# A change to a kernel

A Trainium2 kernel in raw Bass. Each change is traced through the code before it is run; then its result is given, and at the end why.

## The inputs

From the reference program:

~~~python
D_MODEL = 1024
BATCH = 1
SEQ = 2048
DEPTH = 1
DEC_BATCH = 8
DEC_SEQ = 8
PAST_LEN = 16384
PAGE_SIZE = 128
N_MIXERS = 2
SSM_WIDTH = D_MODEL // 2
SSM_GROUP = 16
SSM_GROUPS = SSM_WIDTH // SSM_GROUP
SSM_STATE = 64
SGU_WIDTH = D_MODEL
SGU_HEADS = 8
SGU_HEAD_DIM = SGU_WIDTH // SGU_HEADS
CHUNK = 128
N_EXPERT_GROUPS = 4
EXPERTS_PER_GROUP = 4
N_EXPERTS = N_EXPERT_GROUPS * EXPERTS_PER_GROUP
TOP_K = 2
D_EXPERT = D_MODEL // 4
EPS = 1e-6
kernel_name = "hybrid_s5_sgu_hmoe_step"
_drawn_inputs = setup_inputs
def setup_inputs(seed: int = 0) -> dict:
    key = jax.random.key(seed)
    ks = jax.random.split(key, 32)
    f32 = jnp.float32
    n = jnp.arange(SSM_STATE, dtype=f32)
    return {
        "x_prompt": _normal(ks[0], (BATCH, SEQ, D_MODEL), 1.0),
        "x_sample": _normal(ks[1], (DEC_BATCH, DEC_SEQ, D_MODEL), 1.0),
        "state_ssm_re": _normal(ks[2], (DEC_BATCH, SSM_GROUPS, SSM_STATE), 0.1),
        "state_ssm_im": _normal(ks[3], (DEC_BATCH, SSM_GROUPS, SSM_STATE), 0.1),
        "norm_mix": 1.0 + _normal(ks[4], (DEPTH, D_MODEL), 0.05),
        "norm_ffn": 1.0 + _normal(ks[5], (DEPTH, D_MODEL), 0.05),
        "norm_final": 1.0 + _normal(ks[6], (D_MODEL,), 0.05),
        "ssm_w_in": _normal(ks[7], (D_MODEL, SSM_WIDTH), D_MODEL ** -0.5),
        "ssm_lambda_re": -0.5 + _normal(ks[8], (SSM_GROUPS, SSM_STATE), 0.01),
        "ssm_lambda_im": math.pi * n[None, :] + _normal(ks[9], (SSM_GROUPS, SSM_STATE), 0.01),
        "ssm_log_step": jax.random.uniform(ks[10], (SSM_GROUPS,), f32, math.log(1e-3), math.log(1e-1)),
        "ssm_b_re": _normal(ks[11], (SSM_GROUPS, SSM_STATE, SSM_GROUP), (2 * SSM_GROUP) ** -0.5),
        "ssm_b_im": _normal(ks[12], (SSM_GROUPS, SSM_STATE, SSM_GROUP), (2 * SSM_GROUP) ** -0.5),
        "ssm_c_re": _normal(ks[13], (SSM_GROUPS, SSM_GROUP, SSM_STATE), (2 * SSM_STATE) ** -0.5),
        "ssm_c_im": _normal(ks[14], (SSM_GROUPS, SSM_GROUP, SSM_STATE), (2 * SSM_STATE) ** -0.5),
        "ssm_d": 1.0 + _normal(ks[15], (SSM_GROUPS, SSM_GROUP), 0.1),
        "ssm_w_out": _normal(ks[16], (SSM_WIDTH, 2 * D_MODEL), SSM_WIDTH ** -0.5),
        "sgu_w_in": _normal(ks[17], (D_MODEL, 2 * SGU_WIDTH), D_MODEL ** -0.5),
        "sgu_norm_g": 1.0 + _normal(ks[18], (SGU_WIDTH,), 0.05),
        "sgu_norm_b": _normal(ks[19], (SGU_WIDTH,), 0.02),
        "sgu_w_s": _normal(ks[20], (SGU_HEADS, CHUNK, CHUNK), CHUNK ** -0.5),
        "sgu_b_s": 1.0 + _normal(ks[21], (SGU_HEADS, CHUNK), 0.1),
        "sgu_w_out": _normal(ks[22], (SGU_WIDTH, D_MODEL), SGU_WIDTH ** -0.5),
        "moe_router_group": _normal(ks[23], (DEPTH, D_MODEL, N_EXPERT_GROUPS), D_MODEL ** -0.5),
        "moe_router_expert": _normal(ks[24], (DEPTH, D_MODEL, N_EXPERTS), D_MODEL ** -0.5),
        "moe_w_gate": _normal(ks[25], (DEPTH, N_EXPERTS, D_MODEL, D_EXPERT), D_MODEL ** -0.5),
        "moe_w_up": _normal(ks[26], (DEPTH, N_EXPERTS, D_MODEL, D_EXPERT), D_MODEL ** -0.5),
        "moe_w_down": _normal(ks[27], (DEPTH, N_EXPERTS, D_EXPERT, D_MODEL), D_EXPERT ** -0.5),
    }
def setup_inputs(seed=0):
    import zlib
    import numpy as np
    out = dict(_drawn_inputs(seed))
    spreads = {}
    factors = {}
    for name, (base, spread) in spreads.items():
        noise = np.random.default_rng([zlib.crc32(name.encode()), seed]).standard_normal(out[name].shape)
        drawn = base * np.exp(spread * noise) if base else spread * noise
        out[name] = jnp.asarray(drawn.astype(out[name].dtype))
    for name, factor in factors.items():
        out[name] = (out[name] * factor).astype(out[name].dtype)
    return out
~~~

## The kernel

This version passes the check below. Parts that the changes do not touch are left out, as marked.

~~~python
from contextlib import ExitStack
import concourse.bass as bass
from concourse import mybir
F32 = mybir.dt.float32
I32 = mybir.dt.int32
U32 = mybir.dt.uint32
F32R = mybir.dt.float32r
ALU = mybir.AluOpType
ACT = mybir.ActivationFunctionType
AX = mybir.AxisListType.X
ds = bass.ds
P = 128
D = 1024
SEQ, DECB, DECS = 2048, 8, 8
L = 8
NCH = DECB + SEQ // L
NP_CH = SEQ // L
NT = NCH * L
KD = D // P
W = 512
G, GC, ST = 32, 16, 64
PR = G // 2
CB = W // P
TT = -(-NT // P)
TF = NT // P
LAST = NT - TF * P
NG, NEG, NE = 4, 4, 16
DE = 256
SLOTS = (2 * NT + NE * (P - 1)) // P
EPS = 1e-6
INV_2PI = 0.15915494309189535
ROUND = 12582912.0
PI_HI, PI_MID, PI_LO = 6.28125, 0.0019350051879882812, 3.0199159819e-07
PI_IN = 3.1415925
RSQRT_SEED = 1597463007.0
EW = KD * 2 * DE + (DE // P) * D
CUTS, UP_CUTS = 3, 2
CW = EW // CUTS
FULL = 2 * NT // P
C_EXP, C_AT, C_NEXT, C_USED = (i * SLOTS for i in range(4))
SKIP = 1
NF = 4
def hybrid_kernel(nc, x_rows, x_cols, s0, par, b_in, c_in, d_in, gmix, gffn, gfin, w_in, w_out, w_route,
                  w_gu, w_dn, y_out, st_out):
    uD = nc.dram_tensor("u_by_step", (L, P, CB, NCH), F32, kind="Internal").ap()
    yD = nc.dram_tensor("y_by_block", (CB, P, 8, NCH), F32, kind="Internal").ap()
    x2D = nc.dram_tensor("x_sums", (NT + P, D), F32, kind="Internal").ap()
    xnD = nc.dram_tensor("x_normed", (NT, D), F32, kind="Internal").ap()
    outer = ExitStack()
    with outer:
        scope = [outer]
        def sb(name, shape, dt=F32):
            return scope[0].enter_context(nc.sbuf_tensor(name, shape, dt))
        def sem(name):
            return outer.enter_context(nc.semaphore(name))
        def cut(ap, n):
            return ap[0:n]
        pbig = outer.enter_context(nc.psum_tensor("pbig", [P, 8, 512], F32))
        ident = sb("ident", [P, P])
# ... lines 60 to 67 left out
        cw_of = sb("cw_of", [P, SLOTS])
        ctrl = sb("ctrl", [1, 3 * SLOTS + 1], I32)
        epsc = sb("epsc", [P, 1])
        umix = ExitStack()
        scope[0] = umix
        U = sb("U", [P, G, NCH])
        FO = sb("FO", [P, 2, PR, DECB + 1])
        mix = ExitStack()
        scope[0] = mix
        PAR = sb("PAR", [P, 3, PR])
        s0_sb = sb("s0_sb", [P, 2, PR, DECB])
        BC = sb("BC", [P, 4, PR, GC])
# ... lines 80 to 82 left out
        PW = sb("PW", [P, 3, L + 1, PR])
        PH = sb("PH", [P, 2, 8, PR])
        tq = sb("tq", [P, 4, PR * 4])
        BB = sb("BB", [P, 2, PR, GC])
        WT = sb("WT", [P, 2, PR, NP_CH])
        E = sb("E", [P, 2, PR, L * GC])
        CL = sb("CL", [P, 2, PR, (L + 1) * GC])
        T = sb("T", [P, G, L * GC])
# ... lines 91 to 106 left out
        ES = [sb(f"ES{b}", [P, 2, P]) for b in range(2)]
        NS = [sb(f"NS{b}", [P, 2, P]) for b in range(2)]
        TS = [sb(f"TS{b}", [P, 2, P]) for b in range(2)]
        MZ = [sb(f"MZ{b}", [P, 2, 2, P]) for b in range(2)]
# ... lines 111 to 144 left out
        EE = sb("EE", [P, TT, NG, NEG])
# ... lines 146 to 179 left out
        WR = sb("WR", [P, 2 * EW])
        WH = sb("WH", [P, 2 * EW], F32R)
        WL = sb("WL", [P, 2 * EW], F32R)
# ... lines 183 to 190 left out
        names = """par_in win_in con_in c_g1 c_pool dch w_scaled act_small pws_ready pool_chain tabs_ready
            x_in0 x_in1 sq_done red_done ss_done var_done std_done um_done u_evac u_stored u_in
            k_done k_evac t_in t_zero tr_done mz_done v_done cp_done sp_done y_done yp_done gelu_done fo_done
            y_stored y_in dchb mz_zero st_stored
            wout_in w2_hi w2_lo ys_done ys_hi ys_lo a_done sig_done x2_done xn_done xr_in0 xr_in1 x2_st0 x2_st1 xn_st0 xn_st1 xt_done xt_evac rl_done rl_evac ssq_done dchc
            dchd dche exp_d cnt_done one_hot_done tbl_done ctl_done d_iota d_ready exp_in
            gat0 gat1 xgt_done xgt_evac xgt_lo gu_done h_done sl_done ht_done ht_evac hi_split lo_split dn_done dn_evac wts
acc_done spare_set f_in0 f_in1 f_in2 f_in3 f_sq f_out f_st0 f_st1 f_st2 f_st3 dchf f_std""".split()
        S = {n: sem(n) for n in names}
        block = outer.enter_context(nc.Block())
        def steps(eng, n, step):
            step(0, 0)
            step(1, 1)
            with eng.Fori(1, n // 2) as i:
                step(2 * i, 0)
                step(2 * i + 1, 1)
        def early(t, n=2):
            return isinstance(t, int) and t < n
        class Chain:
            def __init__(self, eng, s):
                self.eng, self.s, self.n = eng, s, 0
            def __call__(self, ins):
                self.n += 1
                ins.then_inc(self.s, 1)
                self.eng.wait_ge(self.s, self.n)
        @block.sync
        def _(sp):
            for dst_, src in ((PAR[:, :, :], par), (s0_sb[:, :, :, :], s0), (BC[:, :, :, :], b_in),
                              (d_sb[:, :], d_in), (gm_sb[:, :], gmix)):
                sp.dma_start(dst_, src).then_inc(S["par_in"], 16)
            sp.dma_start(w1[:, :, :], w_in).then_inc(S["win_in"], 16)
            for j in range(2):
                sp.dma_start(xT[j][:, :, :], x_cols[j]).then_inc(S[f"x_in{j}"], 16)
            sp.dma_start(gf_b[:, :], gffn.partition_broadcast(P)).then_inc(S["con_in"], 16)
            sp.dma_start(gl_b[:, :], gfin.partition_broadcast(P)).then_inc(S["con_in"], 16)
            sp.dma_start(wr_sb[:, :, :], w_route).then_inc(S["con_in"], 16)
            for j in range(L):
# ... lines 228 to 256 left out
            def c_load(t, b, rows=P):
                if not early(t):
                    sp.wait_ge(S["x2_done"], t - 1)
                sp.dma_start(cut(xr[b], rows)[:, :], x_rows[ds(t * P, rows), :]).then_inc(S[f"xr_in{b}"], 16)
            def c_store(t, b, rows=P):
                sp.wait_ge(S["x2_done"], t + 1)
                sp.dma_start(x2D[ds(t * P, rows), :], cut(x2[b], rows)[:, :]).then_inc(S[f"x2_st{b}"], 16)
                sp.wait_ge(S["xn_done"], t + 1)
                sp.dma_start(xnD[ds(t * P, rows), :], cut(xn[b], rows)[:, :]).then_inc(S[f"xn_st{b}"], 16)
# ... lines 266 to 271 left out
            c_load(3, 1)
            with sp.Fori(1, TF // 2 - 1) as i:
                c_store(2 * i, 0)
                c_load(2 * i + 2, 0)
# ... lines 276 to 279 left out
            c_store(TF - 1, 1)
            c_store(TF, 0, LAST)
            sp.wait_ge(S["ctl_done"], 1)
            for e in range(NE):
                if e >= 1:
                    sp.wait_ge(S["wts"], 32 * e)
                if e >= 2:
                    sp.wait_ge(S["lo_split"], CUTS * (e - 1))
                at = e % 2 * EW
                sp.dma_start(WR[:, at:at + KD * 2 * DE], w_gu[e]).then_inc(S["wts"], 16)
                sp.dma_start(WR[:, at + KD * 2 * DE:at + EW], w_dn[e]).then_inc(S["wts"], 16)
            def f_load(t, b, rows=P):
                sp.dma_start(cut(fx[b], rows)[:, :], x2D[ds(t * P, rows), :]).then_inc(S[f"f_in{b}"], 16)
            def f_store(t, b, rows=P):
                sp.wait_ge(S["f_out"], t + 1)
                sp.dma_start(y_out[ds(t * P, rows), :], cut(fo[b], rows)[:, :]).then_inc(S[f"f_st{b}"], 16)
            used = sp.value_load(ctrl[0:1, C_USED:C_USED + 1], min_val=FULL, max_val=SLOTS)
            sp.wait_ge(S["acc_done"], used * 16)
            sp.wait_ge(S["dn_evac"], SLOTS)
            for b in range(NF):
                f_load(b, b)
            with sp.Fori(0, TF // NF - 1) as i:
                for b in range(NF):
                    f_store(NF * i + b, b)
                    f_load(NF * i + (b + NF), b)
            f_store(TF - NF, 0)
            f_load(TF, 0, LAST)
            for b in range(1, NF):
                f_store(TF - NF + b, b)
            f_store(TF, 0, LAST)
            for b in range(NF):
                sp.wait_ge(S[f"f_st{b}"], 16 * (TF // NF + (b == 0)))
        @block.gpsimd
        def _(pool):
            ch = Chain(pool, S["pool_chain"])
            ch(pool.memset(ident[:, :], 0.0))
            ch(pool.affine_select(out=ident[:, :], in_=ident[:, :], compare_op=ALU.not_equal, fill=1.0, base=0,
# ... lines 317 to 324 left out
            def cmul(ore, oim, are, aim, bre, bim, ta, tb):
                ch(pool.tensor_tensor(ta, are, bre, ALU.mult))
                ch(pool.tensor_tensor(ore, aim, bim, ALU.mult))
                ch(pool.tensor_tensor(ore, ta, ore, ALU.subtract))
                ch(pool.tensor_tensor(ta, are, bim, ALU.mult))
                ch(pool.tensor_tensor(oim, aim, bre, ALU.mult))
                ch(pool.tensor_tensor(oim, ta, oim, ALU.add))
            def v4(ap):
                return ap.rearrange("p r (d c) -> p r d c", c=GC)
            def t4(n, m):
                return p1[:, 0:n * m * GC].rearrange("p (r d c) -> p r d c", d=m, c=GC)
            def over_c(ap, m):
                return ap.rearrange("p d r -> p r d").unsqueeze(3).to_broadcast([P, PR, m, GC])
            def over_d(ap, m):
                return ap.unsqueeze(2).to_broadcast([P, PR, m, GC])
            m = L + 1
            cre, cim = over_d(BC[:, 2, :, :], m), over_d(BC[:, 3, :, :], m)
# ... lines 342 to 377 left out
            def b_copy(r, b):
                if not early(r):
                    pool.wait_ge(S["tr_done"], r - 1)
                pool.tensor_copy(ES[b][:, :, :], E[:, :, ds(r, 1), :].rearrange("p a o k -> p a (o k)")).then_inc(S["cp_done"], 1)
                if not early(r):
                    pool.wait_ge(S["y_done"], 2 * r - 2)
                pool.tensor_copy(NS[b][:, :, :], CL[:, :, ds(r, 1), GC:(L + 1) * GC].rearrange("p a o k -> p a (o k)")).then_inc(S["cp_done"], 1)
                pool.tensor_copy(TS[b][:, :, :], T[:, ds(2 * r, 2), :]).then_inc(S["cp_done"], 1)
                pool.tensor_copy(Sp[b][:, :, 0:DECB], s0_sb[:, :, ds(r, 1), :].rearrange("p a o k -> p a (o k)")).then_inc(S["cp_done"], 1)
# ... lines 387 to 389 left out
            def c_copy(t, b, rows=P):
                if not early(t):
                    pool.wait_ge(S["ys_lo"], t - 1)
                pool.tensor_copy(ys[b][:, :, 0:rows], yflat[:, :, ds(t * P, rows)]).then_inc(S["ys_done"], 1)
# ... lines 394 to 398 left out
            for b in range(2):
                pool.wait_ge(S[f"xn_st{b}"], 16 * (TF // 2 + 1 - b))
                pool.wait_ge(S[f"x2_st{b}"], 16 * (TF // 2 + 1 - b))
            pool.iota(iot[:, :], [[1, P]], base=0, channel_multiplier=0, allow_small_or_imprecise_dtypes=True).then_inc(S["d_iota"], 1)
            pool.iota(tokid[:, :], [[P, TT]], base=1, channel_multiplier=1, allow_small_or_imprecise_dtypes=True).then_inc(S["d_iota"], 1)
            pool.iota(spare[:, :], [[0, 1]], base=NT + 1, channel_multiplier=1, allow_small_or_imprecise_dtypes=True).then_inc(S["d_iota"], 1)
            pool.iota(desc[:, :], [[-1, 4]], base=4, channel_multiplier=0, allow_small_or_imprecise_dtypes=True).then_inc(S["d_iota"], 1)
            pool.wait_ge(S["ctl_done"], 1)
            def gather(t):
                if t >= 2:
                    pool.wait_ge(S["xgt_done"], 2 * t - 2)
                pool.indirect_dma_start(xg[t % 2][:, :], None, xnD,
                                        bass.IndirectOffsetOnAxis(ap=token_of[:, t:t + 1], axis=0)).then_inc(S[f"gat{t % 2}"], 16)
            def scatter(t):
                pool.wait_ge(S["dn_evac"], t + 1)
                if t >= 1:
                    pool.wait_ge(S["acc_done"], 16 * t)
                pool.indirect_dma_start(x2D, bass.IndirectOffsetOnAxis(ap=sum_of[:, t:t + 1], axis=0), yo[t % 2][:, :], None,
                                        compute_op=ALU.add).then_inc(S["acc_done"], 16)
            def if_used(transfer, t):
                if t < FULL:
                    transfer(t)
                else:
                    with pool.If(pool.value_load(ctrl[0:1, C_AT + t:C_AT + t + 1], min_val=0, max_val=EW) != SKIP):
                        transfer(t)
            pool.wait_ge(S["spare_set"], 16)
            for t in range(SLOTS + 4):
                if t < SLOTS:
                    if_used(gather, t)
                if t >= 4:
                    if_used(scatter, t - 4)
        @block.scalar
        def _(act):
            act.wait_ge(S["par_in"], 80)
            act.activation(sm[:, 0, :], PAR[:, 2, :], ACT.Exp).then_inc(S["act_small"], 1)
            act.wait_ge(S["dch"], 2)
            act.activation(sm[:, 3, :], sm[:, 1, :], ACT.Exp).then_inc(S["act_small"], 1)
            act.activation(sm[:, 4, :], sm[:, 1, :], ACT.Exp, scale=float(L)).then_inc(S["act_small"], 1)
            act.wait_ge(S["c_g1"], 1)
            act.activation(sm[:, 8, :], sm[:, 6, :], ACT.Sin).then_inc(S["act_small"], 1)
            act.activation(sm[:, 9, :], sm[:, 7, :], ACT.Sin).then_inc(S["act_small"], 1)
            def a_step(j, b):
                i = j // 2 if isinstance(j, int) else None
                act.wait_ge(S[f"x_in{b}"], 8 * (j - b) + 16)
                if not (isinstance(j, int) and j == 0):
                    act.wait_ge(S["red_done"], j)
                act.activation(sq[:, :, :], xT[b][:, :, :], ACT.Square).then_inc(S["sq_done"], 1)
                act.wait_ge(S["var_done"], j + 1)
                act.activation(std[b][:, :], rst[b][:, :], ACT.Sqrt).then_inc(S["std_done"], 1)
# ... lines 448 to 458 left out
            def b_mz(r, b):
                act.wait_ge(S["tr_done"], r + 1)
                if not early(r):
                    act.wait_ge(S["v_done"], r - 1)
                tr = pbig[:, 4, 0:2 * P].rearrange("p (a m) -> p a m", a=2)
                act.activation(MZ[b][:, 0, :, 0:ST], tr[:, :, 0:ST], ACT.Copy).then_inc(S["mz_done"], 1)
                act.activation(MZ[b][:, 1, :, ST:P], tr[:, :, ST:P], ACT.Copy).then_inc(S["mz_done"], 1)
            def b_gelu(r):
                for g in range(2):
                    act.wait_ge(S["yp_done"], 2 * r + g + 1)
                    act.activation(U[:, ds(2 * r + g, 1), :].rearrange("p o k -> p (o k)"), yt[g][:, :],
                                   ACT.Gelu_apprx_tanh).then_inc(S["gelu_done"], 1)
# ... lines 471 to 475 left out
            b_gelu(1)
            with act.Fori(1, PR // 2 - 1) as i:
                b_mz(2 * i + 2, 0)
                b_gelu(2 * i)
# ... lines 480 to 490 left out
            def c_y_hi(t, b, rows=P):
                act.wait_ge(S["ys_done"], t + 1)
                if not early(t):
                    act.wait_ge(S["a_done"], 4 * t - 4)
                act.activation(ysH[b][:, :, 0:rows], ys[b][:, :, 0:rows], ACT.Copy).then_inc(S["ys_hi"], 1)
            def c_gate(t, b, rows=P):
                if not early(t, 1):
                    act.wait_ge(S["x2_done"], t)
                for n in range(2):
                    act.wait_ge(S["a_done"], 4 * t + 3 + n)
                    act.activation(sg[0:rows, n * 512:(n + 1) * 512], pbig[0:rows, 2 + n, :], ACT.Sigmoid).then_inc(S["sig_done"], 1)
                act.wait_ge(S["x2_done"], t + 1)
                act.activation(junk[0:rows, :], x2[b][0:rows, :], ACT.Square, accum_out=ssq[0:rows, ds(t, 1)]).then_inc(S["ssq_done"], 1)
            def c_turned(t, rows=P):
                for n in range(2):
                    act.wait_ge(S["xt_done"], 2 * t + n + 1)
                    if n == 0 and not early(t, 1):
                        act.wait_ge(S["rl_done"], t)
                    act.activation(xnT[:, 4 * n:4 * n + 4, 0:rows],
                                   pbig[:, 4 + n, :].rearrange("p (a m) -> p a m", a=4)[:, :, 0:rows], ACT.Copy).then_inc(S["xt_evac"], 1)
            def c_routed(t, rows=P):
                act.wait_ge(S["rl_done"], t + 1)
                act.activation(logit[0:rows, ds(t, 1), :].rearrange("p o k -> p (o k)"), pbig[0:rows, 6, 0:20], ACT.Copy).then_inc(S["rl_evac"], 1)
# ... lines 514 to 518 left out
            c_turned(0)
            with act.Fori(1, TF // 2 - 1) as i:
                c_y_hi(2 * i + 1, 1)
                c_gate(2 * i, 0)
# ... lines 523 to 541 left out
            c_routed(TF, LAST)
            act.wait_ge(S["exp_in"], 1)
            act.activation(R3[1][:, :, :], R3[0][:, :, :], ACT.Exp).then_inc(S["exp_d"], 1)
            act.wait_ge(S["exp_in"], 2)
            act.activation(R1[5][:, :], R1[4][:, :], ACT.Exp).then_inc(S["exp_d"], 1)
            act.wait_ge(S["ctl_done"], 1)
            def e_x(s, b):
                if not early(s):
                    act.wait_ge(S["gu_done"], s - 1)
                for n in range(2):
                    act.wait_ge(S["xgt_done"], 2 * s + n + 1)
                    act.activation(xgH[b][:, 4 * n:4 * n + 4, :], pbig[:, 4 + n, :].rearrange("p (a m) -> p a m", a=4), ACT.Copy).then_inc(S["xgt_evac"], 1)
            def e_silu(s, b):
                act.wait_ge(S["gu_done"], s + 1)
                if not early(s, 1):
                    act.wait_ge(S["h_done"], s)
                act.activation(sl[:, :], pbig[:, 6, 0:DE], ACT.Silu).then_inc(S["sl_done"], 1)
            def e_y(s, b, maybe=False):
                act.wait_ge(S["dn_done"], s + 2)
                if maybe:
                    with act.If(act.value_load(ctrl[0:1, ds(C_AT + s, 1)], min_val=0, max_val=EW) != SKIP):
                        e_y_out(s, b)
                    with act.Else():
                        act.wait_ge(S["dn_evac"], s)
                        act.nop().then_inc(S["dn_evac"], 1)
                else:
                    e_y_out(s, b)
            def e_y_out(s, b):
                if not early(s):
                    act.wait_ge(S["acc_done"], 16 * s - 16)
                act.wait_ge(S["ctl_done"], 1)
                act.activation(yo[b][:, :].rearrange("p (a m) -> p a m", a=2), pbig[:, 0:2, :], ACT.Copy,
                               scale=cw_of[:, ds(s, 1)]).then_inc(S["dn_evac"], 1)
            def e_word(s):
                return act.value_load(ctrl[0:1, ds(C_NEXT + s, 1)], min_val=0, max_val=EW)
            def e_split(s, to, part):
                with act.If(to != SKIP):
                    if part == 0:
                        e = act.value_load(ctrl[0:1, ds(C_EXP + s, 1)], min_val=0, max_val=NE - 1)
                        act.wait_ge(S["wts"], e * 32 + 64)
                    if not early(s, 1):
                        act.wait_ge(S["dn_done"] if part else S["gu_done"], s + part)
                    act.wait_ge(S["ctl_done"], 1)
                    for c in (range(UP_CUTS), range(UP_CUTS, CUTS))[part]:
                        act.activation(WH[:, ds(to + c * CW, CW)], WR[:, ds(to + c * CW, CW)], ACT.Copy).then_inc(S["hi_split"], 1)
            act.wait_ge(S["wts"], 32)
            for c in range(CUTS):
                act.activation(WH[:, c * CW:(c + 1) * CW], WR[:, c * CW:(c + 1) * CW], ACT.Copy).then_inc(S["hi_split"], 1)
            def e_act(s, b, to, ahead=True, last=False, maybe=False):
                then = None
                if not last:
                    e_split(s, to, 0)
                e_silu(s, b)
                if not last:
                    e_x(s + 1, 1 - b)
                    if ahead:
                        then = e_word(s + 1)
                if not early(s, 1):
                    e_y(s - 1, 1 - b, maybe)
                if not last:
                    e_split(s, to, 1)
                return then
            e_x(0, 0)
            to = e_act(0, 0, e_word(0))
            e_act(1, 1, to, ahead=False)
            for lo, hi, maybe in ((0, FULL // 4, False), (FULL // 4, SLOTS // 4 - 1, True)):
                with act.Fori(lo, hi) as i:
                    to = e_word(4 * i + 2)
                    for n in range(2, 6):
                        to = e_act(4 * i + n, n % 2, to, ahead=n < 5, maybe=maybe)
            e_act(SLOTS - 2, 0, e_word(SLOTS - 2), ahead=False, maybe=True)
            e_act(SLOTS - 1, 1, None, last=True, maybe=True)
            e_y(SLOTS - 1, 1, True)
            def f_norm(t, b, rows=P):
                act.wait_ge(S[f"f_in{b}"], 16 * (t // NF) + 16 if isinstance(t, int) else 4 * (t - b) + 16)
                act.activation(fj[0:rows, :], fx[b][0:rows, :], ACT.Square, accum_out=fss[0:rows, b:b + 1]).then_inc(S["f_sq"], 1)
                act.wait_ge(S["f_sq"], t + 1)
                if not early(t, NF):
                    act.wait_ge(S["f_out"], t - NF + 1)
                act.activation(fnv[0:rows, 0, b:b + 1], fss[0:rows, b:b + 1], ACT.Sqrt, scale=1.0 / D,
                               bias=epsc[0:rows, 0:1]).then_inc(S["f_std"], 1)
            for b in range(NF):
                f_norm(b, b)
            with act.Fori(1, TF // NF) as i:
                for b in range(NF):
                    f_norm(NF * i + b, b)
            f_norm(TF, 0, LAST)
        @block.tensor
        def _(pe):
            pe.wait_ge(S["w_scaled"], KD)
            pe.wait_ge(S["c_pool"], 1)
            for j in range(L):
                b = j % 2
                pe.wait_ge(S[f"x_in{b}"], 16 * (j // 2 + 1))
                for cb in range(CB):
# ... lines 637 to 642 left out
                    if cb == 0:
                        pe.wait_ge(S["red_done"], j + 1)
                        pe.matmul(pbig[:, 4 + b, 0:NCH], ones[:, :], red[b][:, :], start=True, stop=True).then_inc(S["ss_done"], 1)
            pe.wait_ge(S["tabs_ready"], 1)
            pe.wait_ge(S["u_evac"], CB * L)
# ... lines 648 to 673 left out
            def b_out(r, b):
                pe.wait_ge(S["cp_done"], 4 * r + 4)
                pe.wait_ge(S["sp_done"], r + 1)
                for g in range(2):
                    if not early(r, 1):
                        pe.wait_ge(S["yp_done"], 2 * r - 1 + g)
                    h = g * ST
                    out = pbig[:, 5 + g, 0:NCH]
                    pe.matmul(out, TS[b][:, g, :], U[:, ds(2 * r + g, 1), :].rearrange("p o k -> p (o k)"), start=True, stop=False)
                    pe.matmul(out, NS[b][h:h + ST, 0, :], Sp[b][h:h + ST, 0, 0:NCH], start=False, stop=False)
                    pe.matmul(out, NS[b][h:h + ST, 1, :], Sp[b][h:h + ST, 1, 0:NCH], start=False, stop=True).then_inc(S["y_done"], 1)
            b_state(0, 0)
            b_state(1, 1)
# ... lines 687 to 689 left out
            b_state(3, 1)
            with pe.Fori(1, PR // 2 - 1) as i:
                b_out(2 * i, 0)
                b_state(2 * i + 2, 0)
# ... lines 694 to 699 left out
            def c_proj(t, b, ns, rows=P):
                if 2 in ns:
                    pe.wait_ge(S["ys_lo"], t + 1)
                for n in ns:
                    if early(t, 1):
                        pe.wait_ge(S["w2_lo"], 2 * ((2, 3, 0, 1).index(n) + 1))
                    if not early(t, 1):
                        pe.wait_ge(S["sig_done" if n >= 2 else "x2_done"], 2 * t - 3 + n if n >= 2 else t)
                    for k in range(CB):
                        c = slice(n * 512, (n + 1) * 512)
                        pe.matmul(pbig[0:rows, n, :], ysH[b][:, k, 0:rows], w2H[:, k, c], start=(k == 0), stop=False)
                        pe.matmul(pbig[0:rows, n, :], ysH[b][:, k, 0:rows], w2L[:, k, c], start=False, stop=False)
                        mm = pe.matmul(pbig[0:rows, n, :], ysL[b][:, k, 0:rows], w2H[:, k, c], start=False, stop=(k == CB - 1))
                    mm.then_inc(S["a_done"], 1)
            def c_turn(t, b, rows=P):
                pe.wait_ge(S["xn_done"], t + 1)
                for n in range(2):
                    if not early(t, 1):
                        pe.wait_ge(S["xt_evac"], 2 * t - 1 + n)
                    for k in range(4):
                        mm = pe.transpose(pbig[:, 4 + n, k * P:k * P + rows], xn[b][0:rows, (4 * n + k) * P:(4 * n + k + 1) * P],
                                          ident[0:rows, 0:rows])
                    mm.then_inc(S["xt_done"], 1)
            def c_logit(t, rows=P):
                pe.wait_ge(S["xt_evac"], 2 * t + 2)
                if not early(t, 1):
                    pe.wait_ge(S["rl_evac"], t)
                for k in range(KD):
                    mm = pe.matmul(pbig[0:rows, 6, 0:20], xnT[:, k, 0:rows], wr_sb[:, k, :], start=(k == 0), stop=(k == KD - 1))
                mm.then_inc(S["rl_done"], 1)
            def c_step(t, b, rows=P, prev=2):
                c_proj(t, b, (2, 3), rows)
                if prev > 1:
                    c_logit(t - 2)
                c_proj(t, b, (0, 1), rows)
                if prev > 0:
                    c_turn(t - 1, 1 - b)
            c_step(0, 0, prev=0)
            c_step(1, 1, prev=1)
            with pe.Fori(1, TF // 2) as i:
                c_step(2 * i, 0)
                c_step(2 * i + 1, 1)
# ... lines 742 to 745 left out
            pe.wait_ge(S["d_ready"], 1)
            pe.matmul(pbig[:, 0, 0:TT * NE], upper[:, :], EE[:, :, :, :].rearrange("p t g e -> p (t g e)"), start=True, stop=True)
            pe.matmul(pbig[:, 1, 0:TT * NE], ones[:, :], EE[:, :, :, :].rearrange("p t g e -> p (t g e)"), start=True, stop=True).then_inc(S["cnt_done"], 1)
            for n in range(2 * TT):
                pe.wait_ge(S["one_hot_done"], n + 1)
                mm = pe.matmul(pbig[:, 2, 0:2 * SLOTS], oh_lo[n % 4][:, :], oh_hi[n % 4][:, :, :].rearrange("p a s -> p (a s)"), start=(n == 0), stop=(n == 2 * TT - 1))
                mm.then_inc(S["tbl_done"], 1)
            pe.wait_ge(S["ctl_done"], 1)
            pe.nop().then_inc(S["dn_done"], 1)
            def e_turn(s, b, at=None):
                if at is None:
                    e_turn_rows(s, b)
                else:
                    with pe.If(at != SKIP):
                        e_turn_rows(s, b)
                    with pe.Else():
                        pe.wait_ge(S["xgt_lo"], 2 * s)
                        pe.nop().then_inc(S["xgt_done"], 2)
            def e_turn_rows(s, b):
                pe.wait_ge(S[f"gat{b}"], 8 * (s - b) + 16)
                for n in range(2):
                    if not early(s, 1):
                        pe.wait_ge(S["xgt_evac"], 2 * s - 1 + n)
                        pe.wait_ge(S["xgt_lo"], 2 * s - 1 + n)
                    for k in range(4):
                        mm = pe.transpose(pbig[:, 4 + n, k * P:(k + 1) * P], xg[b][:, (4 * n + k) * P:(4 * n + k + 1) * P], ident[:, :])
                    mm.then_inc(S["xgt_done"], 1)
            def e_up(s, b, off, e, maybe):
                pe.wait_ge(S["xgt_evac"], 2 * s + 2)
                if not early(s, 1):
                    pe.wait_ge(S["h_done"], s)
                pe.wait_ge(S["lo_split"], e * CUTS + UP_CUTS)
                pe.wait_ge(S["ctl_done"], 1)
                if maybe:
                    with pe.If(off != SKIP):
                        e_up_products(s, b, off)
                    with pe.Else():
                        pe.nop().then_inc(S["gu_done"], 1)
                else:
                    e_up_products(s, b, off)
            def e_up_products(s, b, off):
                for k in range(KD):
                    w = ds(off + k * 2 * DE, 2 * DE)
                    pe.matmul(pbig[:, 6, :], xgH[b][:, k, :], WH[:, w], start=(k == 0), stop=False)
                    pe.matmul(pbig[:, 6, :], xgH[b][:, k, :], WL[:, w], start=False, stop=False)
                pe.wait_ge(S["xgt_lo"], 2 * s + 2)
                for k in range(KD):
                    mm = pe.matmul(pbig[:, 6, :], xgL[b][:, k, :], WH[:, ds(off + k * 2 * DE, 2 * DE)], start=False, stop=(k == KD - 1))
                mm.then_inc(S["gu_done"], 1)
            def e_hturn(s, b):
                pe.wait_ge(S["h_done"], s + 1)
                if not early(s, 1):
                    pe.wait_ge(S["ht_evac"], s)
                for k in range(2):
                    mm = pe.transpose(pbig[:, 7, k * P:(k + 1) * P], hh[b][:, k * P:(k + 1) * P], ident[:, :])
                mm.then_inc(S["ht_done"], 1)
            def e_down(s, b, off, e, maybe):
                pe.wait_ge(S["ht_evac"], s + 1)
                if not early(s, 1):
                    pe.wait_ge(S["dn_evac"], s)
                pe.wait_ge(S["lo_split"], e * CUTS + CUTS)
                pe.wait_ge(S["ctl_done"], 1)
                if maybe:
                    with pe.If(off != SKIP):
                        e_down_products(s, b, off)
                    with pe.Else():
                        pe.nop().then_inc(S["dn_done"], 1)
                else:
                    e_down_products(s, b, off)
            def e_down_products(s, b, off):
                for n in range(2):
                    for k in range(2):
                        w = ds(off + (KD * 2 * DE + k * D + n * 512), 512)
                        pe.matmul(pbig[:, n, :], hTH[b][:, k, :], WH[:, w], start=(k == 0), stop=False)
                        pe.matmul(pbig[:, n, :], hTH[b][:, k, :], WL[:, w], start=False, stop=False)
                        mm = pe.matmul(pbig[:, n, :], hTL[b][:, k, :], WH[:, w], start=False, stop=(k == 1))
                mm.then_inc(S["dn_done"], 1)
            def words(s):
                return (pe.value_load(ctrl[0:1, ds(C_AT + s, 1)], min_val=0, max_val=EW),
                        pe.value_load(ctrl[0:1, ds(C_EXP + s, 1)], min_val=0, max_val=NE - 1))
            def e_step(s, b, before, last=False, maybe=False):
                now = words(s)
                if before:
                    e_hturn(s - 1, 1 - b)
                e_up(s, b, *now, maybe)
                if not last:
                    e_turn(s + 1, 1 - b, words(s + 1)[0] if maybe else None)
                if before:
                    e_down(s - 1, 1 - b, *before, maybe)
                return now
            e_turn(0, 0)
            now = e_step(0, 0, None)
            e_step(1, 1, now)
            half = FULL // 4
            for lo, hi, maybe in ((0, half, False), (half, SLOTS // 4 - 1, True)):
                with pe.Fori(lo, hi) as i:
                    now = words(4 * i + 1)
                    for n in range(2, 6):
                        now = e_step(4 * i + n, n % 2, now, maybe=maybe)
            now = e_step(SLOTS - 2, 0, words(SLOTS - 3), maybe=True)
            now = e_step(SLOTS - 1, 1, now, last=True, maybe=True)
            e_hturn(SLOTS - 1, 1)
            e_down(SLOTS - 1, 1, *now, True)
        @block.vector
        def _(dve):
            ch = Chain(dve, S["dch"])
            tt, ts, stt = dve.tensor_tensor, dve.tensor_scalar, dve.scalar_tensor_tensor
            dve.wait_ge(S["par_in"], 80)
            lr, li = PAR[:, 0, :], PAR[:, 1, :]
            dve.wait_ge(S["act_small"], 1)
            dt_, lrdt, ang, mag, mag8 = (sm[:, k, :] for k in range(5))
            ch(tt(lrdt, lr, dt_, ALU.mult))
            ch(tt(ang, li, dt_, ALU.mult))
            n_, r_, rh, sn, sh, cs, t_ = sm[:, 5, :], sm[:, 6, :], sm[:, 7, :], sm[:, 8, :], sm[:, 9, :], sm[:, 10, :], sm[:, 11, :]
            ch(ts(n_, ang, INV_2PI, ROUND, ALU.mult, ALU.add))
            ch(ts(n_, n_, ROUND, None, ALU.subtract))
            ch(stt(r_, n_, -PI_HI, ang, ALU.mult, ALU.add))
            ch(stt(r_, n_, -PI_MID, r_, ALU.mult, ALU.add))
            ch(stt(r_, n_, -PI_LO, r_, ALU.mult, ALU.add))
            ch(ts(r_, r_, PI_IN, -PI_IN, ALU.min, ALU.max))
            ch(ts(rh, r_, 0.5, None, ALU.mult))
# ... lines 867 to 873 left out
            def cmul(ore, oim, are, aim, bre, bim, ta, tb):
                ch(tt(ta, are, bre, ALU.mult))
                ch(tt(tb, aim, bim, ALU.mult))
                ch(tt(ore, ta, tb, ALU.subtract))
                ch(tt(ta, are, bim, ALU.mult))
                ch(tt(tb, aim, bre, ALU.mult))
                ch(tt(oim, ta, tb, ALU.add))
            def unit(re, im, ore, oim):
                ta, tb = tq[:, 2, 0:PR], tq[:, 3, 0:PR]
                ch(tt(ta, re, re, ALU.mult))
                ch(tt(tb, im, im, ALU.mult))
                ch(tt(ta, ta, tb, ALU.add))
                ch(ts(ta, ta, -0.5, 1.5, ALU.mult, ALU.add))
                ch(tt(ore, re, ta, ALU.mult))
                ch(tt(oim, im, ta, ALU.mult))
# ... lines 889 to 892 left out
            ch(tt(PW[:, 1, 1, :], mag, sn, ALU.mult))
            for lo in (1, 2, 4):
                def bc(a):
                    return PW[:, a, lo:lo + 1, :].to_broadcast([P, lo, PR])
                v0 = tq[:, 0, 0:lo * PR].rearrange("p (d r) -> p d r", r=PR)
                v1 = tq[:, 1, 0:lo * PR].rearrange("p (d r) -> p d r", r=PR)
                cmul(PW[:, 0, lo + 1:2 * lo + 1, :], PW[:, 1, lo + 1:2 * lo + 1, :], PW[:, 0, 1:lo + 1, :], PW[:, 1, 1:lo + 1, :],
                     bc(0), bc(1), v0, v1)
            ch(ts(PW[:, 2, :, :], PW[:, 1, :, :], -1.0, None, ALU.mult))
# ... lines 902 to 945 left out
            NB = 12
            def b_scan(r, b):
                at = [0]
                def lk(ins, n=1):
                    at[0] += 1
                    ins.then_inc(S["dchb"], 1)
                    dve.wait_ge(S["dchb"], NB * r + at[0])
# ... lines 953 to 974 left out
            def b_y(r):
                for g in range(2):
                    dve.wait_ge(S["y_done"], 2 * r + g + 1)
                    if not early(r, 1):
                        dve.wait_ge(S["gelu_done"], 2 * r - 1 + g)
                    stt(yt[g][:, :], U[:, ds(2 * r + g, 1), :].rearrange("p o k -> p (o k)"), d_sb[:, ds(2 * r + g, 1)],
                        pbig[:, 5 + g, 0:NCH], ALU.mult, ALU.add).then_inc(S["yp_done"], 1)
            b_scan(0, 0)
            b_scan(1, 1)
            b_y(0)
            with dve.Fori(1, PR // 2) as i:
                b_scan(2 * i, 0)
                b_y(2 * i - 1)
# ... lines 988 to 998 left out
            def c_y_lo(t, b, rows=P):
                dve.wait_ge(S["ys_hi"], t + 1)
                tt(ysL[b][:, :, 0:rows], ys[b][:, :, 0:rows], ysH[b][:, :, 0:rows].bitcast(F32), ALU.subtract).then_inc(S["ys_lo"], 1)
            NC = 12
            def c_mix(t, b, rows=P):
                at = [0]
                def lk(ins):
                    at[0] += 1
                    ins.then_inc(S["dchc"], 1)
                    dve.wait_ge(S["dchc"], NC * t + at[0])
# ... lines 1009 to 1032 left out
            c_mix(0, 0)
            with dve.Fori(1, TF // 2) as i:
                c_y_lo(2 * i, 0)
                c_mix(2 * i - 1, 1)
# ... lines 1037 to 1044 left out
            def b4(ap):
                return ap.unsqueeze(2).to_broadcast(n3)
            def first_max(oh, src, mx, ta):
                dch(dve.tensor_reduce(mx, src, AX, ALU.max))
                dch(tt(ta, src, b4(mx), ALU.is_equal))
                dch(tt(ta, ta, desc[:, :].unsqueeze(1).to_broadcast(n3), ALU.mult))
                dch(dve.tensor_reduce(R1[11][:, :], ta, AX, ALU.max))
                dch(tt(oh, ta, b4(R1[11][:, :]), ALU.is_equal))
# ... lines 1053 to 1121 left out
            def word(c):
                return ctrl[:, c:c + SLOTS]
            dch(dve.tensor_copy(word(C_EXP), e_))
            dch(ts(word(C_AT), word(C_EXP), 1, None, ALU.bitwise_and))
            f_, n_ = eof[:, 1, :], eof[:, 2, :]
            dch(tt(cmpe[:, :, :], beg[0:1, :].unsqueeze(1).to_broadcast([1, SLOTS, NE]), iot[0:1, 0:SLOTS].unsqueeze(2).to_broadcast([1, SLOTS, NE]), ALU.is_equal))
            dch(dve.tensor_reduce(f_, cmpe[:, :, 0:NE - 1], AX, ALU.add))
            dch(ts(n_, word(C_AT), -float(EW), float(EW - SKIP), ALU.mult, ALU.add))
            dch(tt(n_, n_, f_, ALU.mult))
            dch(ts(word(C_NEXT), n_, float(SKIP), None, ALU.add))
            dch(ts(n_, iot[0:1, 0:SLOTS], cum[0:1, NE - 1:NE], float(SKIP - EW), ALU.is_ge, ALU.mult))
            dch(stt(word(C_AT), word(C_AT), float(EW), n_, ALU.mult, ALU.add))
            dch(dve.tensor_copy(ctrl[:, C_USED:C_USED + 1], cum[0:1, NE - 1:NE]))
            dve.wait_ge(S["tbl_done"], 2 * TT)
            held = pbig[:, 2, 0:SLOTS]
# ... lines 1137 to 1140 left out
            dch(dve.tensor_copy(cw_of[:, :], pbig[:, 2, SLOTS:2 * SLOTS]))
            dve.nop().then_inc(S["ctl_done"], 1)
            def e_x_lo(s, b):
                for n in range(2):
                    dve.wait_ge(S["xgt_evac"], 2 * s + n + 1)
                    if n == 0 and not early(s):
                        dve.wait_ge(S["gu_done"], s - 1)
                    tt(xgL[b][:, 4 * n:4 * n + 4, :], pbig[:, 4 + n, :].rearrange("p (a m) -> p a m", a=4),
                       xgH[b][:, 4 * n:4 * n + 4, :].bitcast(F32), ALU.subtract).then_inc(S["xgt_lo"], 1)
            def e_h(s, b):
                dve.wait_ge(S["sl_done"], s + 1)
                if not early(s):
                    dve.wait_ge(S["ht_done"], s - 1)
                tt(hh[b][:, :], sl[:, :], pbig[:, 6, DE:2 * DE], ALU.mult).then_inc(S["h_done"], 1)
            def e_ht(s, b):
                dve.wait_ge(S["ht_done"], s + 1)
                if not early(s):
                    dve.wait_ge(S["dn_done"], s)
                ht = pbig[:, 7, 0:2 * P].rearrange("p (a m) -> p a m", a=2)
                dve.tensor_copy(hTH[b][:, :, :], ht).then_inc(S["dche"], 1)
                dve.wait_ge(S["dche"], s + 1)
                tt(hTL[b][:, :, :], ht, hTH[b][:, :, :].bitcast(F32), ALU.subtract).then_inc(S["ht_evac"], 1)
            def e_word(s):
                return dve.value_load(ctrl[0:1, ds(C_NEXT + s, 1)], min_val=0, max_val=EW)
            def e_split(s, to, part):
                with dve.If(to != SKIP):
                    e = dve.value_load(ctrl[0:1, ds(C_EXP + s, 1)], min_val=0, max_val=NE - 1)
                    for c in (range(UP_CUTS), range(UP_CUTS, CUTS))[part]:
                        dve.wait_ge(S["hi_split"], e * CUTS + (CUTS + c + 1))
                        dve.wait_ge(S["ctl_done"], 1)
                        w = ds(to + c * CW, CW)
                        tt(WL[:, w], WR[:, w], WH[:, w].bitcast(F32), ALU.subtract).then_inc(S["lo_split"], 1)
            for c in range(CUTS):
                dve.wait_ge(S["hi_split"], c + 1)
                w = ds(c * CW, CW)
                tt(WL[:, w], WR[:, w], WH[:, w].bitcast(F32), ALU.subtract).then_inc(S["lo_split"], 1)
            e_x_lo(0, 0)
            def e_step(s, b, to, ahead=True, last=False):
                then = None
                if not last:
                    e_split(s, to, 0)
                e_h(s, b)
                if not last:
                    e_x_lo(s + 1, 1 - b)
                    if ahead:
                        then = e_word(s + 1)
                e_ht(s, b)
                if not last:
                    e_split(s, to, 1)
                return then
            to = e_step(0, 0, e_word(0))
            e_step(1, 1, to, ahead=False)
            with dve.Fori(0, SLOTS // 4 - 1) as i:
                to = e_word(4 * i + 2)
                for n in range(2, 6):
                    to = e_step(4 * i + n, n % 2, to, ahead=n < 5)
            e_step(SLOTS - 2, 0, e_word(SLOTS - 2), ahead=False)
            e_step(SLOTS - 1, 1, None, last=True)
            def f_scale(t, b, rows=P):
                dve.wait_ge(S["f_std"], t + 1)
                dve.reciprocal(fnv[0:rows, 1, b:b + 1], fnv[0:rows, 0, b:b + 1]).then_inc(S["dchf"], 1)
                dve.wait_ge(S["dchf"], t + 1)
                if not early(t, NF):
                    dve.wait_ge(S[f"f_st{b}"], 16 * (t // NF) if isinstance(t, int) else 4 * (t - b))
                stt(fo[b][0:rows, :], fx[b][0:rows, :], fnv[0:rows, 1, b:b + 1], gl_b[0:rows, :], ALU.mult, ALU.mult).then_inc(S["f_out"], 1)
            for b in range(NF):
                f_scale(b, b)
            with dve.Fori(1, TF // NF) as i:
                for b in range(NF):
                    f_scale(NF * i + b, b)
            f_scale(TF, 0, LAST)
def kernel(**inputs):
    import numpy as np
    import concourse.bacc as bacc
    from concourse.bass_utils import run_bass_kernel_spmd as run
    a = {k: np.asarray(v) for k, v in inputs.items()}
    def order(p, s):
        rows = np.concatenate([s.reshape(NCH - NP_CH, L, -1), p.reshape(NP_CH, L, -1)], 0)
        return np.ascontiguousarray(rows.transpose(1, 0, 2))
    def states(x):
        x = x.reshape(x.shape[:-2] + (PR, 2, ST))
        x = np.moveaxis(x, (-2, -1, -3), (0, 1, 2))
        x = x.reshape((P, PR) + x.shape[3:])
        return x
    x = order(a["x_prompt"], a["x_sample"])
    x_rows = x.reshape(NT, D)
# ... lines 1227 to 1230 left out
    def chans(v):
        return v.reshape(PR, 2, ST, GC).transpose(1, 2, 0, 3).reshape(P, PR, GC)
    bc = np.stack([chans(a["ssm_b_re"]), chans(a["ssm_b_im"]),
                   chans(a["ssm_c_re"].transpose(0, 2, 1)), chans(a["ssm_c_im"].transpose(0, 2, 1))], 1)
# ... lines 1235 to 1246 left out
    arrays = {k: np.ascontiguousarray(v) for k, v in arrays.items()}
    nc = bacc.Bacc("TRN2", target_bir_lowering=False, num_devices=1)
    ins = {k: nc.dram_tensor(f"in_{k}", v.shape, mybir.dt.from_np(v.dtype), kind="ExternalInput").ap()
           for k, v in arrays.items()}
    y_out = nc.dram_tensor("out_y", (NT, D), F32, kind="ExternalOutput").ap()
    st_out = nc.dram_tensor("out_st", (P, 2, PR, DECB + 1), F32, kind="ExternalOutput").ap()
# ... lines 1253 to 1258 left out
    c = np.ascontiguousarray
    return (c(y[DECB:].reshape(1, SEQ, D)), c(y[:DECB].reshape(DECB, DECS, D)),
            c(st[0, DECB:]), c(st[1, DECB:]), c(st[0, :DECB]), c(st[1, :DECB]), None)
~~~

## The check

Each version is built for the chip and then run in the instruction-level simulator with its race detector on. The run must end, and the outputs must be finite and agree with the reference within bounds. A version can fail by a data race, a semaphore race, a deadlock, NaN or inf, wrong values, a read of memory that it has not written, or a refusal by the build. The simulator fills memory that was never written with NaN and refuses most reads of bytes that still belong to an earlier tile. The race detector takes semaphore waits and drains, with what follows from them, as order. Queue order serves between TensorE's matmuls and transposes, except in the row-tile case below; on another engine it does not order a compute instruction's write after an earlier compute instruction's read, whatever the distance. It also counts as data races, when nothing orders them, two engines on one PSUM bank and 32-partition quadrant, reads included; two matmuls from different row tiles of one tiling mode into one bank and quadrant; and two Pool instructions in which different Q7 cores both read or both write the same 16 partitions, the cores being counted from each operand's start partition. A wait on an engine's compute instruction covers its earlier compute instructions. Most reads of SBUF or PSUM bytes last written under another tensor's name are refused, padding included.

## Change 1, to the kernel above

~~~diff
--- before.py
+++ after.py
@@ -206,6 +206,8 @@
                 step(2 * i + 1, 1)
         def early(t, n=2):
             return isinstance(t, int) and t < n
+        def used(eng, t):
+            return eng.value_load(ctrl[0:1, ds(C_AT + t, 1)], min_val=0, max_val=EW) != SKIP
         class Chain:
             def __init__(self, eng, s):
                 self.eng, self.s, self.n = eng, s, 0
@@ -295,7 +297,6 @@
                 sp.dma_start(y_out[ds(t * P, rows), :], cut(fo[b], rows)[:, :]).then_inc(S[f"f_st{b}"], 16)
             used = sp.value_load(ctrl[0:1, C_USED:C_USED + 1], min_val=FULL, max_val=SLOTS)
             sp.wait_ge(S["acc_done"], used * 16)
-            sp.wait_ge(S["dn_evac"], SLOTS)
             for b in range(NF):
                 f_load(b, b)
             with sp.Fori(0, TF // NF - 1) as i:
@@ -419,7 +420,7 @@
                 if t < FULL:
                     transfer(t)
                 else:
-                    with pool.If(pool.value_load(ctrl[0:1, C_AT + t:C_AT + t + 1], min_val=0, max_val=EW) != SKIP):
+                    with pool.If(used(pool, t)):
                         transfer(t)
             pool.wait_ge(S["spare_set"], 16)
             for t in range(SLOTS + 4):
@@ -559,7 +560,7 @@
             def e_y(s, b, maybe=False):
                 act.wait_ge(S["dn_done"], s + 2)
                 if maybe:
-                    with act.If(act.value_load(ctrl[0:1, ds(C_AT + s, 1)], min_val=0, max_val=EW) != SKIP):
+                    with act.If(used(act, s)):
                         e_y_out(s, b)
                     with act.Else():
                         act.wait_ge(S["dn_evac"], s)
@@ -604,14 +605,19 @@
             e_x(0, 0)
             to = e_act(0, 0, e_word(0))
             e_act(1, 1, to, ahead=False)
-            for lo, hi, maybe in ((0, FULL // 4, False), (FULL // 4, SLOTS // 4 - 1, True)):
-                with act.Fori(lo, hi) as i:
-                    to = e_word(4 * i + 2)
-                    for n in range(2, 6):
-                        to = e_act(4 * i + n, n % 2, to, ahead=n < 5, maybe=maybe)
-            e_act(SLOTS - 2, 0, e_word(SLOTS - 2), ahead=False, maybe=True)
-            e_act(SLOTS - 1, 1, None, last=True, maybe=True)
-            e_y(SLOTS - 1, 1, True)
+            def four(i, maybe):
+                to = e_word(4 * i + 2)
+                for n in range(2, 6):
+                    to = e_act(4 * i + n, n % 2, to, ahead=n < 5, maybe=maybe)
+            with act.Fori(0, FULL // 4) as i:
+                four(i, False)
+            with act.Fori(FULL // 4, SLOTS // 4 - 1) as i:
+                with act.If(used(act, 4 * i + 1)):
+                    four(i, True)
+            with act.If(used(act, SLOTS - 3)):
+                e_act(SLOTS - 2, 0, e_word(SLOTS - 2), ahead=False, maybe=True)
+                e_act(SLOTS - 1, 1, None, last=True, maybe=True)
+                e_y(SLOTS - 1, 1, True)
             def f_norm(t, b, rows=P):
                 act.wait_ge(S[f"f_in{b}"], 16 * (t // NF) + 16 if isinstance(t, int) else 4 * (t - b) + 16)
                 act.activation(fj[0:rows, :], fx[b][0:rows, :], ACT.Square, accum_out=fss[0:rows, b:b + 1]).then_inc(S["f_sq"], 1)
@@ -836,16 +842,20 @@
             e_turn(0, 0)
             now = e_step(0, 0, None)
             e_step(1, 1, now)
-            half = FULL // 4
-            for lo, hi, maybe in ((0, half, False), (half, SLOTS // 4 - 1, True)):
-                with pe.Fori(lo, hi) as i:
-                    now = words(4 * i + 1)
-                    for n in range(2, 6):
-                        now = e_step(4 * i + n, n % 2, now, maybe=maybe)
-            now = e_step(SLOTS - 2, 0, words(SLOTS - 3), maybe=True)
-            now = e_step(SLOTS - 1, 1, now, last=True, maybe=True)
-            e_hturn(SLOTS - 1, 1)
-            e_down(SLOTS - 1, 1, *now, True)
+            def four(i, maybe):
+                now = words(4 * i + 1)
+                for n in range(2, 6):
+                    now = e_step(4 * i + n, n % 2, now, maybe=maybe)
+            with pe.Fori(0, FULL // 4) as i:
+                four(i, False)
+            with pe.Fori(FULL // 4, SLOTS // 4 - 1) as i:
+                with pe.If(used(pe, 4 * i + 1)):
+                    four(i, True)
+            with pe.If(used(pe, SLOTS - 3)):
+                now = e_step(SLOTS - 2, 0, words(SLOTS - 3), maybe=True)
+                now = e_step(SLOTS - 1, 1, now, last=True, maybe=True)
+                e_hturn(SLOTS - 1, 1)
+                e_down(SLOTS - 1, 1, *now, True)
         @block.vector
         def _(dve):
             ch = Chain(dve, S["dch"])
@@ -1190,12 +1200,18 @@
                 return then
             to = e_step(0, 0, e_word(0))
             e_step(1, 1, to, ahead=False)
-            with dve.Fori(0, SLOTS // 4 - 1) as i:
+            def four(i):
                 to = e_word(4 * i + 2)
                 for n in range(2, 6):
                     to = e_step(4 * i + n, n % 2, to, ahead=n < 5)
-            e_step(SLOTS - 2, 0, e_word(SLOTS - 2), ahead=False)
-            e_step(SLOTS - 1, 1, None, last=True)
+            with dve.Fori(0, FULL // 4) as i:
+                four(i)
+            with dve.Fori(FULL // 4, SLOTS // 4 - 1) as i:
+                with dve.If(used(dve, 4 * i + 1)):
+                    four(i)
+            with dve.If(used(dve, SLOTS - 3)):
+                e_step(SLOTS - 2, 0, e_word(SLOTS - 2), ahead=False)
+                e_step(SLOTS - 1, 1, None, last=True)
             def f_scale(t, b, rows=P):
                 dve.wait_ge(S["f_std"], t + 1)
                 dve.reciprocal(fnv[0:rows, 1, b:b + 1], fnv[0:rows, 0, b:b + 1]).then_inc(S["dchf"], 1)
~~~

### Trace

1. The hunks, in order.
 - New helper `used(eng, t)`: loads `ctrl` word `C_AT + t` and compares it with `SKIP`.
 - sync: `sp.wait_ge(S["dn_evac"], SLOTS)` is removed ahead of the first `f_load`, which reads x2D and writes fx.
 - Pool: the same load is spelled through `used`.
 - ACT `e_y`: the same.
 - ACT loops: the loop over slots 2..33 stays plain. The later trips, and the closing block for the last two slots, go under `act.If(used(...))`.
 - PE: the same split and gates, with `e_hturn` and `e_down` of the last slot inside.
 - DVE: one loop becomes two, with the same gates.

2. Constants. NCH = 8 + 256 = 264 and NT = 2112, so TF = 16 and LAST = 64. SLOTS = (4224 + 2032) // 128 = 48 and FULL = 33. The first loop has i = 0..7 (slots 2..33). The second has i = 8, 9, 10 (slots 34..45), and the end block has 46 and 47. C_AT = 48, so `C_AT + 47` = 95 lies inside 3 * 48 + 1 = 145 words.

3. Names. In the sync block `used = sp.value_load(...)` makes a local name, and that function never calls the helper. Pool, ACT, PE and DVE have no such assignment, so they reach the outer helper. Each `four` is local to its block and is called with that engine's loop index.

4. Is the gate word final, and is it the same on all engines? DVE writes it through chained `dch(...)` instructions, the last being `stt(word(C_AT), ...)`, and then raises `ctl_done`. ACT and PE pass `wait_ge(S["ctl_done"], 1)` before their slot code, and DVE waits on each chained write itself. With u slots used, `is_ge` against `cum[NE-1]` adds SKIP - EW for s >= u. For odd expert 15 the word becomes EW + 1 - EW = 1. For used slots it is 0 or EW. Thus the gate is monotone in the slot, and three engines take the same branch.

5. Does a skipped body leave a used slot unfinished? Body i runs `e_act(4i+2..4i+5)`, so its `e_y` calls cover slots 4i+1..4i+4, and PE's `e_down` covers the same four. The gate tests 4i+1, the oldest pending slot. Take u = 41. Body 8 tests slot 33: taken, finishing 33..36. Body 9 tests 37: taken, finishing 37..40. Body 10 tests 41: skipped. The end block tests 45: skipped. Slots 0..40 are evacuated. With u = 42, body 10 is taken and finishes slot 41. With u = 46, slot 45 opens the end block, where `e_act(46)` runs `e_y(45)`. The boundary is right in every case.

6. Does a taken body wait for something that another engine skipped? Body 9 with u = 41 runs slots 38..41 and prepares 42. PE `e_step(41)` calls `e_turn(42)`. Word 42 is SKIP, so the Else branch waits `xgt_lo` >= 84 and adds 2 to `xgt_done`, giving 86. ACT `e_x(42)` waits for 85 and 86. DVE `e_x_lo(42)` waits `xgt_evac` 85 and 86. Before that, `xgt_lo` 84 comes from DVE `e_x_lo(41)`, inside the same body. PE `e_down(40)` gives `dn_done` = 42 counting the initial nop, and ACT `e_y(40)` waits 42, so `dn_evac` = 41. All three stop at matching counts.

7. Pool. `scatter(40)` waits `dn_evac` >= 41, which is met. Slots 41..47 do not transfer. `acc_done` ends at 16 * 41 = 656, exactly what sync waits for through `used * 16`. The removed wait asked for 48, which skipped bodies no longer reach.

8. Weights. Could a skipped body hold a split that sync or PE needs? `C_NEXT` differs from SKIP only where a slot is the first of one of experts 0..14. Expert 15's split hangs on the first slot of expert 14, a used slot when that expert has tokens. Sync's largest wait there is `lo_split` 3 * 14 = 42, produced at or before that slot. These inputs route about 264 pairs to each expert, so no trailing expert is expected to be empty. The unconditional `e_turn(34)` in slot 33 needs u >= 35; rounding 16 groups up makes u near 41, and the change leaves that call alone.

9. What did the removed wait order? For x2D, all accumulates are covered: each scatter waits for the previous one's 16 counts, and sync waits for the final total. The Trainium skill's DMA page says the full increment means all data landed, so reads of x2D see finished sums.

10. Does fx share bytes with something the tail still touches? WR, WH and WL take 3 * 49,152 = 147,456 bytes. xg, xgH, xgL and yo take 32,768 if each buffer of a pair holds 1024 words, and hh, hTH, hTL and sl about 7 KiB. fx, fo and fj need about 36,864 more, passing 208 KiB, so fx probably reuses expert-phase bytes. Those declarations are left out.

11. If fx lies over WR: the last readers of WR are DVE's subtractions for expert 15. PE's `e_down(u-1)` waits `lo_split` >= 48, then `dn_done`, `dn_evac` and `acc_done` follow. That chain covers WR, and tail slots do not split, because their `C_NEXT` is SKIP. yo is covered by `acc_done`, and xg by PE's work on used slots.

12. If fx lies over xgH, xgL, hh or hTH, the tail is exposed. DVE `e_h(41)` and `e_x_lo(42)` are not ordered with the last real `e_y`, and sync no longer waits for them. Nothing printed shows such a placement, so this stays a possibility.

13. PSUM and f phase. Final-phase code uses no PSUM, and its `f_*` counts do not depend on the counts that now stop short. Loads for the gates follow the form already used by `e_word` on ACT and DVE and by `words` on PE. Nesting If inside a loop's If adds no new operand kind.

14. Forecast: gates, slot pipeline and semaphore totals agree for every u that the inputs plausibly give. The riskiest new access is the early write of fx while tail slots still run; for x2D and for WR bytes it is closed by `sp.wait_ge(S["acc_done"], used * 16)`. A race through an unseen overlap with xgH or similar remains the chief alternative. A pass is the likeliest outcome.

Verdict before the run: it passes the check (chance of passing: 69 in 100).

### Result

The version deadlocked.

~~~text
DeadlockException: Deadlock detected!
simulate(): machine quiescent with 7 timeline(s) still parked — deadlock:
  The program has branches, so an instruction said to be still to come may never run.
  Core 0: DVE is stuck at I-9631 (EventSemaphore, just before kernel.py:1170): ht_done (Sem180) is 41 and must be >= 42. PE I-6595 (Matmult, kernel.py:806) would have added 1, but PE has gone past it and it hasn't run.
  Core 0: ACT is stuck at I-3242 (Activation, kernel.py:623): f_in0 (Sem189) is 16 and must be >= 32. SP I-375 (DMACopy, kernel.py:294) would add 16, but comes 3 instructions after I-9874, where SP is stuck; 1 more instruction would add to it.
  Core 0: PE is stuck at I-9859 (EventSemaphore): barrier_Pool_Activation_PE_DVE_SP_release (Sem97) is 0 and must be >= 1. PL I-9866 (EventSemaphore) would add 4, but comes 1 instruction after I-9865, where PL is stuck.
  Core 0: SP is stuck at I-9874 (FusedRegOps, just before kernel.py:297): f_out (Sem194) is 0 and must be >= 1. DVE I-9792 (TensorScalarPtr, kernel.py:1221) would add 1, but comes 59 instructions after I-9631, where DVE is stuck; 8 more instructions would add to it.
  Core 0: PL is stuck at I-9865 (EventSemaphore, just after kernel.py:417): barrier_Pool_Activation_PE_DVE_SP_gather (Sem96) is 1 and must be >= 4. ACT I-9856 (Drain, just after kernel.py:627) would add 1, but comes 22 instructions after I-3242, where ACT is stuck; 2 more instructions would add to it.
~~~

## Why change 1 failed

Another version passed the same check. Against the failing version:

~~~diff
--- before.py
+++ after.py
@@ -558,9 +558,11 @@
                     act.wait_ge(S["h_done"], s)
                 act.activation(sl[:, :], pbig[:, 6, 0:DE], ACT.Silu).then_inc(S["sl_done"], 1)
             def e_y(s, b, maybe=False):
+                in_use = used(act, s) if maybe else None
                 act.wait_ge(S["dn_done"], s + 2)
                 if maybe:
-                    with act.If(used(act, s)):
+                    act.wait_ge(S["ctl_done"], 1)
+                    with act.If(in_use):
                         e_y_out(s, b)
                     with act.Else():
                         act.wait_ge(S["dn_evac"], s)
@@ -829,9 +831,9 @@
             def words(s):
                 return (pe.value_load(ctrl[0:1, ds(C_AT + s, 1)], min_val=0, max_val=EW),
                         pe.value_load(ctrl[0:1, ds(C_EXP + s, 1)], min_val=0, max_val=NE - 1))
-            def e_step(s, b, before, last=False, maybe=False):
+            def e_step(s, b, before, last=False, maybe=False, turned=False):
                 now = words(s)
-                if before:
+                if before and not turned:
                     e_hturn(s - 1, 1 - b)
                 e_up(s, b, *now, maybe)
                 if not last:
@@ -845,14 +847,16 @@
             def four(i, maybe):
                 now = words(4 * i + 1)
                 for n in range(2, 6):
-                    now = e_step(4 * i + n, n % 2, now, maybe=maybe)
+                    now = e_step(4 * i + n, n % 2, now, maybe=maybe, turned=maybe and n == 2)
             with pe.Fori(0, FULL // 4) as i:
                 four(i, False)
+            e_hturn(FULL // 4 * 4 + 1, 1)
             with pe.Fori(FULL // 4, SLOTS // 4 - 1) as i:
                 with pe.If(used(pe, 4 * i + 1)):
                     four(i, True)
+                    e_hturn(4 * i + 5, 1)
             with pe.If(used(pe, SLOTS - 3)):
-                now = e_step(SLOTS - 2, 0, words(SLOTS - 3), maybe=True)
+                now = e_step(SLOTS - 2, 0, words(SLOTS - 3), maybe=True, turned=True)
                 now = e_step(SLOTS - 1, 1, now, last=True, maybe=True)
                 e_hturn(SLOTS - 1, 1)
                 e_down(SLOTS - 1, 1, *now, True)
~~~

The three gated engines cut the slot pipeline at different depths. DVE's `e_step(s)` ends with `e_ht(s)`, which waits `ht_done` >= s + 1. PE turns slot s one step later: `e_step(s, ...)` calls `e_hturn(s - 1, 1 - b)`.

DVE body i = 9 covers slots 38..41, so its `e_ht(41)` needs `ht_done` 42. PE's body 9 turns only slots 37..40, which leaves 41. The turn of 41 opens PE's body 10, gated by `used(pe, 4 * i + 1)` on slot 41. The message shows PE past it with `ht_done` at 41, so that gate was closed. DVE never reaches `f_scale`; SP then waits on `f_out` and ACT on `f_in0` 32.

The repair adds `e_hturn(4 * i + 5, 1)` inside each taken body and `e_hturn(FULL // 4 * 4 + 1, 1)`, slot 33, before the gated loop. `turned` stops a second turn of the same slot. In body 9 the moved turn waits `h_done` 42, which DVE's `e_h(41)` supplies before its `e_ht(41)`. That cures the missing increment.

A chip would hang too: no instruction that runs adds the count, and the Trainium skill's page on debugging hangs lists unsatisfiable semaphore waits as a cause.

The trace in hindsight. Step 6 asked the right question but checked only `xgt_done`, `xgt_lo`, `xgt_evac`, `dn_done` and `dn_evac`, then stated "All three stop at matching counts." `ht_done` was never counted. Step 5 listed what a skipped body owes from `e_y` and `e_down` only, and passed over the `e_hturn(s - 1, 1 - b)` call in the same PE step. Setting that beside `dve.wait_ge(S["ht_done"], s + 1)` in `e_ht(s)` gives 41 against 42.

Step 5's "The boundary is right in every case" holds only for the evacuation of used slots, not for the turns that DVE waits on. With u = 42 body 10 runs, DVE's `e_ht(45)` needs 46, and the closed end block holds that turn. By this arithmetic every u from 33 to 45 hangs (not run, save the one case). Step 13 is wrong that the final phase does not depend on counts that stop short: `f_scale` stands behind `e_ht` on DVE. Step 14's claim that the slot pipeline and semaphore totals agree for every plausible u is false for the same reason.

The possible overlap of fx in step 12 was not reported. The passing version does not restore the removed `dn_evac` wait either.

To carry over. When one condition gates loop bodies of a pipeline that spans several engines, count every semaphore at the edge between a taken and a skipped body, since an engine that runs one slot behind leaves its last increment in the skipped body.
